# A change to a kernel

A Trainium2 kernel in raw Bass. Each change is traced through the code before it is run; then its result is given, and at the end why.

## The inputs

From the reference program:

~~~python
D_MODEL = 1024
BATCH = 1
SEQ = 512
DEPTH = 1
EPS = 1e-6
NEG_INF = -1e30
FORCE_SCORE = 1e4
N_BRANCH = 3
GMLP_WIDTH = 1024
GMLP_GROUPS = 4
GMLP_GROUP_DIM = GMLP_WIDTH // GMLP_GROUPS
GMLP_CHUNK = 128
NSA_HEADS = 16
NSA_KV_GROUPS = 4
NSA_HEAD_DIM = 64
NSA_HPG = NSA_HEADS // NSA_KV_GROUPS
NSA_Q_WIDTH = NSA_HEADS * NSA_HEAD_DIM
NSA_KV_WIDTH = NSA_KV_GROUPS * NSA_HEAD_DIM
CMP_BLOCK = 32
CMP_STRIDE = 16
CMP_HIDDEN = 256
SEL_BLOCK = 64
SEL_TOP_N = 16
WINDOW = 512
NSA_Q_CHUNK = 64
RNN_WIDTH = 1024
RNN_HEADS = 16
RNN_HEAD_DIM = RNN_WIDTH // RNN_HEADS
CONV_WIDTH = 4
LRU_C = 8.0
D_FF = -(-8 * D_MODEL // (3 * 256)) * 256
IN_SPLITS = (GMLP_WIDTH, GMLP_WIDTH, NSA_Q_WIDTH, 6 * NSA_KV_WIDTH, N_BRANCH * NSA_HEADS, RNN_WIDTH, RNN_WIDTH, N_BRANCH * D_MODEL)
D_IN = sum(IN_SPLITS)
DEPTH_2 = 2
HEAD_DIM = 64
N_HEADS_A = 8
N_HEADS_B = 8
N_KV_HEADS_B = 2
DILATED_BRANCHES = ((128, 1), (512, 4), (2048, 16))
WINDOW_B = 128
REL_BUCKETS = 32
RWKV_HEAD = 64
def setup_inputs(seed=0):
    out = dict(first_inputs(seed))
    for name, value in second_inputs(seed + 1).items():
        if name != "x":
            out[name + "_2"] = value
    return out
def setup_inputs(seed=0):
    import zlib
    import numpy as np
    out = dict(_drawn_inputs(seed))
    spreads = {}
    factors = {'gmlp_ln_b': 2.707,
     'nsa_pe_k': 8.0,
     'rnn_ba': 4.947,
     'rnn_bx': 3.595,
     'attn_sink_2': 8.0,
     'rk_gn_w_2': 2.744,
     'rk_gn_b_2': 6.57,
     'rk_w1_2': 6.127,
     'rk_w2_2': 5.954}
    for name, (base, spread) in spreads.items():
        noise = np.random.default_rng([zlib.crc32(name.encode()), seed]).standard_normal(out[name].shape)
        drawn = base * np.exp(spread * noise) if base else spread * noise
        out[name] = __import__('jax').numpy.asarray(drawn.astype(out[name].dtype))
    for name, factor in factors.items():
        out[name] = (out[name] * factor).astype(out[name].dtype)
    return out
~~~

## The kernel

This version passes the check below. Parts that the changes do not touch are left out, as marked.

~~~python
import math
import numpy as np
import concourse.bass as bass
# ... lines 4 to 9 stand in the diff
P = 128
S = 512
D = 1024
NB = D // P
QT = S // P
# ... lines 15 to 22 left out
HFF = NFF // 2
# ... lines 24 to 26 left out
NH = 16
NCMP = 31
CH = 64
NCH = S // CH
LEVELS = (2, 4, 8, 16, 32)
DECAY = math.exp(-0.5)
# ... lines 33 to 38 stand in the diff
          ("w_rr", "w_rw", "w_rk", "w_ra", "w_rv", "w_rg1"), ("w_ro",), ("w_m110", "w_m210", "w_m111", "w_m211"))
STREAM = [("w_v", 8192), ("w_u", 8192), ("w_q", 8192), ("w_kv", 8192), ("w_vt", 4096),
          ("wk1", 4096), ("wv1", 4096), ("w_xr", 8192), ("w_rg", 8192)]
STREAM += [(f"w_mb{c}", 2 * NB * 1024) for c in range(3)]
# ... lines 43 to 74 left out
    def at(self, *event):
        if self.counting:
            return self.values.get(event)
        return self.values[event]
class Lane:
    def __init__(self, name, e, signals):
        self.name, self.e, self.signals, self.met, self.newest = name, e, signals, {}, None
    def wait_ge(self, mark):
        if mark is None or self.signals.counting:
            return
        sem, value = mark
        if self.met.get(sem.name, 0) < value:
            self.met[sem.name] = value
            self.e.wait_ge(sem, value)
    def up(self, name, *events, by=1):
        s = self.signals
        s.counts[name] = s.counts.get(name, 0) + by
        self.newest = (s.semaphore(name), s.counts[name])
        for event in events:
            s.values[event] = self.newest
        return self.newest[0], by
    def mark(self, *event):
        self.signals.values[event] = self.newest
# ... lines 98 to 105 left out
def memory(nc, I, out):
    g = Core()
    g.I, g.out, g.sig = I, out, Signals(nc)
    g.at = g.sig.at
    base = -(-nc.sbuf_base // 64) * 64
    g.psum = [nc.alloc_psum_tensor(f"bank{i}", [P, 512], F32) for i in range(8)]
    g.bank_of, g.bank_last, g.turn, g.rotating = {}, {}, 0, ROT
    def area(name, at, n, dtype=F32):
        assert at + n <= (nc.sbuf_usable_end - base) // 4, (name, at, n)
        return nc.alloc_sbuf_tensor_at(name, [P, n], dtype, offset=base + 4 * at)[:, :]
    def pair(name, at, n):
        return [area(f"{name}_hi", at, n, F32R), area(f"{name}_lo", at + n, n, F32R)]
    def three(ap, b):
        return ap.rearrange("p (a b) -> p a b", b=b)
    class Shelf:
        def __init__(self, name, at, size):
            self.ap, self.top, self.size = area(name, at, size), 0, size
        def take(self, n):
            a = self.ap[:, self.top:self.top + n]
            self.top += n
            assert self.top <= self.size, (self.top, self.size)
            return a
        def take3(self, a, b):
            return three(self.take(a * b), b)
# ... lines 130 to 134 left out
    END = 53200
# ... lines 136 to 139 left out
    g.vec, at = {}, 0
# ... lines 141 to 143 left out
    g.ident, g.tri, g.ones, g.bd, g.bdm = (k.take(P) for _ in range(5))
    g.eps = k.take(4)
    g.xT = three(area("x", X0, NB * S), S)
    g.split = pair("weights", SLOT0, 3 * UNIT)
    L = Core()
    g.L1 = L
    L.hs = pair("h", W0, NB * S)
    a = Shelf("branches", W0 + 2 * NB * S, 3 * NB * S)
    L.yA, L.yB, L.yC = (a.take3(NB, S) for _ in range(3))
    W1 = W0 + 5 * NB * S
    a = Shelf("gmlp", W1, END - W1)
    L.r = a.take(S)
    L.V = a.take3(QT, D)
    L.lng, L.lnb = a.take(D), a.take(D)
    L.wsT, L.bsB = a.take3(4, P), a.take3(4, P)
    L.row_sums = a.take(QT * 2)
    L.st = three(a.take(QT * 4), 4)
    L.uT = a.take3(NB, S)
    L.q = [L.uT[:, j, :] for j in range(2)]
# ... lines 163 to 174 stand in the diff
    L.kc = a.take(4 * NCMP)
    L.vcS = a.take3(4, 64)
    L.w2 = a.take(4 * 64).rearrange("p (a b c) -> p a b c", a=2, b=2)
    L.cneg = three(a.take(QT * NCMP), NCMP)
# ... lines 179 to 188 stand in the diff
    L.a2 = [a.take(S) for _ in range(2)]
    L.bda, L.bdx = a.take3(NB, P), a.take3(NB, P)
    L.xs = [a.take(S + 3) for _ in range(2)]
    L.c8 = a.take(NB)
    L.sp_t = a.take3(6, NB)
    L.ys = pair("y", W1, NB * S)
    a = Shelf("merge", W1 + 2 * NB * S, END - W1 - 2 * NB * S)
    L.mg = a.take3(NB, S)
    L.rm = a.take(S)
    both = a.take(3 * S)
    L.gt, L.tt = [both[:, j * S:(j + 1) * S] for j in range(2)], both[:, 2 * S:3 * S]
    L.qm = L.gt
# ... lines 201 to 211 left out
    A.oT, A.qT = a.take3(NB, S), a.take3(NB, S)
# ... lines 213 to 225 left out
    A.Pb = [a.take3(QT, S) for _ in range(3)]
    A.PT = [a.take(S) for _ in range(NPT)]
    A.nm = a.take3(3, 8 * QT)
# ... lines 229 to 255 left out
    lent = g.xT.rearrange("p a b -> p (a b)")
# ... lines 257 to 259 left out
    R.X, R.Y = (a.take3(2 * NCH, CH) for _ in range(2))
# ... lines 261 to 291 left out
def bank(g, pe, key, i=None):
    if i is None:
        i = g.turn % g.rotating
        g.turn += 1
    if i in g.bank_last:
        pe.wait_ge(g.at("drained", g.bank_last[i]))
    g.bank_last[i] = key
    g.bank_of[key] = i
    return g.psum[i]
def filled(g, lane, key):
    lane.wait_ge(g.at("filled", key))
    return g.psum[g.bank_of[key]]
# ... lines 304 to 306 left out
def end(g, lane, phase):
    g.sig.values[("end", phase, lane.name)] = lane.newest
# ... lines 309 to 350 left out
def pe_gemm(g, pe, name, kt, blocks, part, ready, reads=False, after=None):
    for nb in blocks:
        key = (name, nb)
        ps = bank(g, pe, key)
# ... lines 355 to 376 left out
def pe_token_gemm(g, pe, name, sets, part, ready):
    for n in range(sets):
        banks = [bank(g, pe, (name, (n, qt))) for qt in range(QT)]
# ... lines 380 to 451 left out
def drain_copy(g, lane, key, dst, src, *events, last=True):
    events = events + ((("drained", key),) if last else ())
    if lane.name == "act":
        return lane.e.activation(dst, src, ACT.Copy).then_inc(*lane.up("act_drained", *events))
    return lane.e.tensor_copy(dst, src).then_inc(*lane.up("dve_drained", *events))
# ... lines 457 to 460 left out
def pe_front(g, pe):
    L = g.L1
# ... lines 463 to 467 left out
    for fb in range(NB):
        ps = bank(g, pe, ("mixed", fb))
        for n in range(QT):
            pe.wait_ge(g.at("ln", n))
            m = pe.e.matmul(ps[:, n * P:(n + 1) * P], L.V[:, n, fb * P:(fb + 1) * P], L.wsT[:, fb // 2, :], start=True, stop=True,
                            skip_group_check=True)
        m.then_inc(*pe.up("pe_mixed", ("filled", ("mixed", fb))))
    end(g, pe, "front")
def act_front(g, act):
    L = g.L1
# ... lines 478 to 485 left out
    for what, i in token_steps("w_v", 2):
# ... lines 487 to 489 left out
        half, qt = i
        act.e.activation(L.V[:, qt, half * 512:half * 512 + 512], filled(g, act, ("w_v", i))[:, :], ACT.Gelu_apprx_tanh,
                         accum_out=L.row_sums[:, 2 * qt + half:2 * qt + half + 1]).then_inc(
            *act.up("act_v", ("v", i), ("drained", ("w_v", i))))
    for qt in range(QT):
# ... lines 495 to 508 left out
    L, st = g.L1, g.L1.st
# ... lines 510 to 518 left out
        for qt in range(QT):
            dve.wait_ge(g.at("v", (half, qt)))
    dve.wait_ge(g.at("ln_consts"))
    for qt in range(QT):
# ... lines 523 to 541 left out
        ps = filled(g, dve, ("mixed", fb))
# ... lines 543 to 548 left out
def pool_front(g, pool):
    L, I = g.L1, g.I
    for dst, src in ((g.vec_t, I["vecs"][:, :]), (g.ident, I["ident"][:, :]), (g.tri, I["tri"][:, :]), (g.bd, I["bd"][:, :])):
# ... lines 552 to 555 left out
    pool.e.dma_start(g.xT, I["xT"].rearrange("(k p) t -> p k t", p=P)).then_inc(*pool.up("x_landed", ("x_loaded",), by=16))
    for dst, src in ((L.lng, I["ln_g"][0, :].partition_broadcast(P)), (L.lnb, I["ln_b"][0, :].partition_broadcast(P)),
                     (L.wsT, I["wsT"].rearrange("p (a b) -> p a b", b=P)),
                     (L.bsB, I["bs"][0, :].partition_broadcast(P).rearrange("p (a b) -> p a b", b=P))):
        pool.e.dma_start(dst, src).then_inc(*pool.up("ln_landed", ("ln_consts",), by=16))
# ... lines 561 to 567 left out
def pe_nsa_in(g, pe):
    L = g.L1
# ... lines 570 to 572 left out
    ps = bank(g, pe, "gates")
# ... lines 574 to 582 left out
    ps = bank(g, pe, "gates_t")
    pe.wait_ge(g.at("drained", "gates"))
    for qt in range(QT):
# ... lines 586 to 588 left out
def kv_parts(L, nb, ps):
    what, half = nb // 2, nb % 2
    out = []
    for gi in range(2):
        grp = 2 * half + gi
        src = ps[64 * gi:64 * gi + 64, :]
        if what < 2:
            dst = (L.kc2, L.vc2)[what]
# ... lines 597 to 603 stand in the diff
    fence(g, act, "front")
    for s in first_units(1):
        act_unit(g, act, s)
    for what, i in gemm_steps("w_q", NB, range(NB)):
        if what == "unit":
            act_unit(g, act, i)
        elif turns(i) == "act":
            act.e.activation(L.qT[:, i, :], filled(g, act, ("w_q", i))[:, :], ACT.Copy, scale=0.125).then_inc(
                *act.up("act_drained", ("drained", ("w_q", i))))
    for what, i in gemm_steps("w_kv", NB, range(8)):
# ... lines 614 to 620 stand in the diff
        if what == "unit":
# ... lines 622 to 627 stand in the diff
    act.e.activation(L.gat, ps[:, 0:192].rearrange("p (a b) -> p a b", b=48), ACT.Sigmoid).then_inc(
        *act.up("act_drained", ("drained", "gates_t")))
    end(g, act, "nsa_in")
def dve_nsa_in(g, dve):
    L = g.L1
    fence(g, dve, "front")
    for what, i in gemm_steps("w_q", NB, range(NB)):
        if what == "unit":
            low_unit(g, dve, i)
        elif turns(i) == "dve":
            dve.e.tensor_scalar(L.qT[:, i, :], filled(g, dve, ("w_q", i))[:, :], 0.125, None, ALU.mult).then_inc(
                *dve.up("dve_drained", ("drained", ("w_q", i))))
    for what, i in gemm_steps("w_kv", NB, range(8)):
# ... lines 641 to 647 stand in the diff
        if what == "unit":
            low_unit(g, dve, i)
        elif turns(i[1]) == "dve":
            drain_copy(g, dve, ("w_vt", i), L.VV[:, i[1], :], filled(g, dve, ("w_vt", i))[:, :])
    low_part(g, dve, "gate_w", L.gw, L.gws)
    drain_copy(g, dve, "gates", L.gT[0:48, :], filled(g, dve, "gates")[0:48, :])
    end(g, dve, "nsa_in")
# ... lines 655 to 666 stand in the diff
    end(g, pool, "nsa_in")
def pe_compress(g, pe):
    L = g.L1
    fence(g, pe, "nsa_in")
    for kind in range(2):
        name = ("wk1", "wv1")[kind]
        src, pv = (L.kc2, L.vc2)[kind], g.vec[("pe_k", "pe_v")[kind]]
        for hb in range(2):
# ... lines 675 to 683 left out
            m.then_inc(*pe.up("pe_raw", ("raw_read", piece), ("filled", ("hid", 2 * kind + hb))))
    ps = bank(g, pe, "kc")
    pe.wait_ge(g.at("w2_loaded"))
    pe.wait_ge(g.at("hidden"))
    for hb in range(2):
        m = pe.e.matmul(ps[0:64, 0:124], L.w2[:, 0, hb, :], L.hid[:, hb, 0:124], start=hb == 0, stop=hb == 1, skip_group_check=True)
    m.then_inc(*pe.up("pe_cmp", ("filled", "kc")))
    ps = bank(g, pe, "vc")
    for grp in range(4):
        for hb in range(2):
            m = pe.e.matmul(ps[0:NCMP, grp * 64:grp * 64 + 64], L.hid[:, 2 + hb, grp * NCMP:(grp + 1) * NCMP], L.w2[:, 1, hb, :],
                            start=hb == 0, stop=hb == 1, skip_group_check=True)
# ... lines 696 to 709 stand in the diff
    for c in range(4):
        ps = filled(g, act, ("hid", c))
        act.e.activation(L.peb[:, c:c + 1], ps[:, 128:129], ACT.Copy).then_inc(*act.up("act_peb"))
        act.wait_ge(act.newest)
# ... lines 714 to 756 stand in the diff
    pool.e.dma_start(L.w2, I["w_cmp2"].rearrange("p (a b c) -> p a b c", a=2, b=2)).then_inc(
# ... lines 758 to 885 stand in the diff
    pe_gemm(g, pe, "w_xr", NB, range(NB), part_of(L.hs), lambda nb, k: ())
    pe.wait_ge(g.at("diagonals"))
    for nb in range(NB):
        for j, w in enumerate((L.bda, L.bdx)):
            ps = bank(g, pe, ("ri", nb, j))
            pe.wait_ge(g.at("conv", nb))
            pe.e.matmul(ps[:, :], w[:, nb, :], L.xc[:, nb, :], start=True, stop=True, skip_group_check=True).then_inc(
# ... lines 893 to 895 left out
def act_rglru(g, act):
    L = g.L1
# ... lines 898 to 901 left out
    act.e.activation(L.sp_t[:, 1, :], L.sp_t[:, 0, :], ACT.Exp).then_inc(*act.up("act_lam", ("lam_exp",)))
    for what, i in gemm_steps("w_xr", NB, range(NB)):
# ... lines 904 to 909 left out
        act.e.activation(L.xs[i % 2][:, 3:S + 3], filled(g, act, ("w_xr", i))[:, :], ACT.Copy).then_inc(
            *act.up("act_xs", ("xs", i), ("drained", ("w_xr", i))))
    for nb in range(NB):
        for j, (dst, bias) in enumerate(((L.rr, "rnn_ba"), (L.ii, "rnn_bx"))):
            act.e.activation(dst[:, nb, :], filled(g, act, ("ri", nb, j))[:, :], ACT.Sigmoid, bias=g.vec[bias][:, nb:nb + 1]).then_inc(
                *act.up("act_ri", ("ri", nb), ("drained", ("ri", nb, j))))
    act_decays(g, act, range(4))
    for what, i in gemm_steps("w_rg", NB, range(NB)):
# ... lines 918 to 920 left out
        act.e.activation(L.gl[:, i, :], filled(g, act, ("w_rg", i))[:, :], ACT.Gelu_apprx_tanh).then_inc(
            *act.up("act_rg", ("rg", i), ("drained", ("w_rg", i))))
# ... lines 923 to 930 left out
    L = g.L1
# ... lines 932 to 938 left out
    L = g.L1
# ... lines 940 to 967 left out
    L = g.L1
# ... lines 969 to 978 left out
    L = g.L1
# ... lines 980 to 1014 left out
    L, I = g.L1, g.I
# ... lines 1016 to 1023 left out
    for dst, name in ((L.bda, "rnn_wa"), (L.bdx, "rnn_wx")):
        for par in range(2):
# ... lines 1026 to 1030 left out
    L = g.L1
# ... lines 1032 to 1043 left out
    L = g.L1
# ... lines 1045 to 1060 left out
        src = (L.yB, L.yC, L.mg)[c]
# ... lines 1062 to 1078 left out
    L = g.L1
# ... lines 1080 to 1100 left out
        src = (L.yB, L.yC, L.mg)[c]
# ... lines 1102 to 1115 left out
    L = g.L1
# ... lines 1117 to 1187 left out
def dve_ffn(g, dve):
# ... lines 1189 to 1192 left out
    for j in range(2):
        name = f"w_fi{j}"
        for what, i in gemm_steps(name, NB, range(2 * HFF)):
# ... lines 1196 to 1198 left out
            elif i % 2 == 1:
                ps = filled(g, dve, (name, i))
                dve.wait_ge(g.at("silu", j, nb))
                if nb >= 2 or j:
                    before = (j, nb - 2) if nb >= 2 else (j - 1, HFF - 2 + (nb + HFF) % 2)
# ... lines 1204 to 1220 left out
def pe_attn_in(g, pe):
# ... lines 1222 to 1227 left out
    for half in range(2):
        ps = bank(g, pe, ("bv", half))
        pe.e.matmul(ps[0:16, :], A.tab[0:32, :], A.oh[0:32, half * 512:half * 512 + 512], start=True, stop=True,
                    skip_group_check=True).then_inc(*pe.up("pe_bias", ("filled", ("bv", half))))
# ... lines 1232 to 1235 left out
    ps = bank(g, pe, "vb")
    for qt in range(QT):
# ... lines 1238 to 1242 left out
    for qt in range(QT):
        ps = bank(g, pe, ("va", qt))
# ... lines 1245 to 1272 left out
    for qt in (1, 3):
# ... lines 1274 to 1301 left out
    for qt in (0, 2):
# ... lines 1303 to 1305 left out
    A, I = g.A, g.I
    fence(g, pool, "ffn")
    for dst, src in ((A.oh[0:32, :], I["onehot"][:, :]), (A.tab[0:32, :], I["rel_table"][:, :]),
                     (A.sink, I["sink"][0, :].partition_broadcast(P))):
# ... lines 1310 to 1326 left out
def pe_attn_scores(g, pe, h):
    A = g.A
    K = A.kT[:, h % 2, h // 2, :] if h < 8 else A.kb[:, h % 2, (h - 8) // 4, :]
    for qt in range(QT):
        a0, a1 = keys(h, qt)
        ps = bank(g, pe, ("ascore", h, qt))
        pe.e.matmul(ps[:, 0:a1 - a0], A.qT[:, h // 2, qt * P:(qt + 1) * P], K[:, a0:a1], start=True, stop=True,
                    skip_group_check=True).then_inc(*pe.up("pe_score", ("filled", ("ascore", h, qt))))
        yield
def pe_attn_values(g, pe, h, o):
    A = g.A
    def value(kt):
        _, a0, a1 = queries(h, kt)
        b0 = 64 * (h % 2)
        V = A.VA[:, kt, h * 64:h * 64 + 64] if h < 8 else A.VB[:, kt, (h - 8) // 4 * 64:(h - 8) // 4 * 64 + 64]
        pe.wait_ge(g.at("apt", h, kt))
        if kt == 0 and h % 2 == 0:
            bank(g, pe, ("ao", h // 2), 6 + (h // 2) % 2)
        pe.e.matmul(o[b0:b0 + 64, a0:a1], V, A.PT[(4 * h + kt) % NPT][:, a0:a1], start=kt == 0, stop=kt == QT - 1,
                    skip_group_check=True).then_inc(*pe.up("pe_value", ("apt_read", h, kt)))
    pe.wait_ge(g.at("aweights", h))
    for kt in range(QT):
        qs, _, _ = queries(h, kt)
        ps = bank(g, pe, ("apt", h, kt))
        for qt in qs:
            m = pe.e.transpose(ps[:, qt * P:(qt + 1) * P], A.Pb[h % 3][:, qt, kt * P:(kt + 1) * P], g.ident)
        m.then_inc(*pe.up("pe_pt", ("filled", ("apt", h, kt))))
        if kt == QT - 1:
            pe.mark("aweights_read", h)
        yield
        if kt > 0:
            value(kt - 1)
# ... lines 1359 to 1370 stand in the diff
        alternate(pe_attn_scores(g, pe, h))
    for h in range(NH):
        o = g.psum[6 + (h // 2) % 2]
        alternate(pe_attn_scores(g, pe, h + 2) if h + 2 < NH else iter(()), pe_attn_values(g, pe, h, o))
    end(g, pe, "attn")
def act_attn_exps(g, act, h):
    A, buf = g.A, h % 3
    m = A.nm[:, buf, :].rearrange("p (c q) -> p c q", q=QT)
    for qt in range(QT):
        yield
    act.wait_ge(g.at("amaximum", h))
    for qt in range(QT):
        a0, a1 = keys(h, qt)
        pb = A.Pb[buf][:, qt, a0:a1]
        act.e.activation(pb, pb, ACT.Exp, bias=m[:, 1, qt:qt + 1], accum_out=m[:, 2, qt:qt + 1]).then_inc(
            *act.up("act_exp", ("aexp", h)))
    if h >= 8:
        act.e.activation(m[:, 3, :], m[:, 1, :], ACT.Exp, bias=A.sink[:, h - 8:h - 7]).then_inc(*act.up("act_exp", ("aexp", h)))
def act_attn_values(g, act, h):
    A = g.A
    for kt in range(QT):
        _, a0, a1 = queries(h, kt)
# ... lines 1393 to 1395 left out
        drain_copy(g, act, ("apt", h, kt), A.PT[(4 * h + kt) % NPT][:, a0:a1], filled(g, act, ("apt", h, kt))[:, a0:a1], ("apt", h, kt))
        yield
def act_attn(g, act):
# ... lines 1399 to 1402 left out
    for h in range(NH):
        alternate(act_attn_exps(g, act, h + 2) if h + 2 < NH else iter(()), act_attn_values(g, act, h))
        if h % 2 == 1:
            drain_copy(g, act, ("ao", h // 2), A.oT[:, h // 2, :], filled(g, act, ("ao", h // 2))[:, :])
    end(g, act, "attn")
def dve_attn_scores(g, dve, h):
    A, buf = g.A, h % 3
    m = A.nm[:, buf, :].rearrange("p (c q) -> p c q", q=QT)
    for qt in range(QT):
        a0, a1 = keys(h, qt)
        n, off, pb = a1 - a0, 384 - qt * P + a0, A.Pb[buf][:, qt, a0:a1]
        ps = filled(g, dve, ("ascore", h, qt))
# ... lines 1415 to 1420 left out
        dve.e.tensor_reduce(m[:, 0, qt:qt + 1], pb, AX.X, ALU.max).then_inc(*dve.up("dve_maximum"))
# ... lines 1422 to 1425 left out
        dve.e.tensor_tensor(m[:, 0, :], m[:, 0, :], A.sink[:, h - 8:h - 7].broadcast_to((P, QT)), ALU.max).then_inc(*dve.up("dve_maximum"))
        dve.wait_ge(dve.newest)
    dve.e.tensor_scalar(m[:, 1, :], m[:, 0, :], -1.0, None, ALU.mult).then_inc(*dve.up("dve_maximum", ("amaximum", h)))
def dve_attn_weights(g, dve, h):
    A, buf = g.A, h % 3
# ... lines 1431 to 1433 left out
        dve.e.tensor_tensor(m[:, 2, :], m[:, 2, :], m[:, 3, :], ALU.add).then_inc(*dve.up("dve_weights"))
# ... lines 1435 to 1437 left out
    for qt in range(QT):
        pb = A.Pb[buf][:, qt, slice(*keys(h, qt))]
        dve.e.tensor_scalar(pb, pb, m[:, 4, qt:qt + 1], None, ALU.mult).then_inc(*dve.up("dve_weights", ("aweights", h)))
# ... lines 1441 to 1452 left out
    A, I = g.A, g.I
# ... lines 1454 to 1456 left out
    for dst, src in ((A.mA, I["maskA"][:, :]), (A.mB, I["maskB"][:, :])):
# ... lines 1458 to 1462 left out
        src = bass.AP(tensor=sc.tensor, offset=sc.offset + h * 1024, ap=[[1, P], [1, 896]])
# ... lines 1464 to 1536 left out
    M, nm = g.M[layer], f"mlp{layer}"
# ... lines 1538 to 1562 left out
    M, nm = g.M[layer], f"mlp{layer}"
# ... lines 1564 to 1585 left out
    M, nm = g.M[layer], f"mlp{layer}"
# ... lines 1587 to 1592 left out
MIXES = ((0, "w_rr", NB), (1, "w_rw", 1), (2, "w_rk", NB), (4, "w_ra", 1), (3, "w_rv", NB), (5, "w_rg1", 2))
# ... lines 1594 to 1701 left out
    for _ in range(n):
# ... lines 1703 to 1707 left out
    ps = bank(g, pe, ("kk2", b))
# ... lines 1709 to 1714 left out
        ps = bank(g, pe, ("decay_in", b, d))
        pe.e.matmul(ps[:, :], R.wd[b % 2][own, 0, :], lw[own], start=True, stop=True, skip_group_check=True).then_inc(
            *pe.up("pe_head", ("filled", ("decay_in", b, d))))
        ps = bank(g, pe, ("rate_in", b, d))
# ... lines 1719 to 1734 left out
    act.e.activation(R.kk, R.kk, ACT.Exp, scale=-0.5).then_inc(*act.up("act_head", ("kk_inverse", b)))
    yield
    for d in range(2):
        at = slice(8 * d + b, 8 * d + b + 1)
# ... lines 1739 to 1763 left out
    act.e.activation(R.sg, R.sg, ACT.Exp, scale=DECAY).then_inc(*act.up("act_head", ("e2", b)))
# ... lines 1765 to 1769 left out
    ps = filled(g, dve, ("kk2", b))
# ... lines 1771 to 1838 left out
        ps = bank(g, pe, (name, b, d))
# ... lines 1840 to 1873 left out
        ps = bank(g, pe, ("x", b, 0, d))
# ... lines 1875 to 1906 left out
        ps = bank(g, pe, ("g1", b, d))
# ... lines 1908 to 1913 left out
    def block(name, dst, d, level=None):
        key = (name, b, d) if level is None else (name, b, level, d)
# ... lines 1916 to 1962 left out
        ps = filled(g, dve, ("bonus", b, e))
        dst = (R.kT, R.vT)[e][:, b, :]
# ... lines 1965 to 2021 left out
    before, answer = (packed(small[:, j * P:(j + 1) * P]) for j in range(2))
    change = packed(change[:, 0:P])
    for i in range(NCH):
        at = [(d, (i, NCH - 1 - i)[d]) for d in range(2)]
# ... lines 2026 to 2067 left out
    before, answer = (packed(g.psum[4][:, j * P:(j + 1) * P]) for j in range(2))
# ... lines 2069 to 2092 left out
        ps = bank(g, pe, ("variance", b, d))
# ... lines 2094 to 2099 left out
        ps = bank(g, pe, ("o_gate", b, d))
# ... lines 2101 to 2123 left out
        act.e.activation(R.sq, R.sq, ACT.Exp, scale=-0.5).then_inc(*act.up("act_tail", ("o_root", b, d)))
# ... lines 2125 to 2139 left out
        ps = filled(g, dve, ("o_gate", b, d))
# ... lines 2141 to 2175 left out
    R, I = g.R, g.I
    fence(g, pool, "rwkv_in")
    for dst, src in ((R.lm, I["levels"].rearrange("p (d l a) -> p d l a", d=2, l=6)),
                     (R.mM, I["maskM"].rearrange("p (d a t) -> p d a t", d=2, a=2)),
                     (R.eye, I["eyes"][:, 0:CH]), (R.centre, I["eyes"][:, CH:P]), (R.rm, I["starts"][0, :].partition_broadcast(P))):
# ... lines 2181 to 2262 left out
    dve_rwkv_out(g, dve)
    dve_mlp(g, dve, 1)
def pool_program(g, pool):
# ... lines 2266 to 2272 stand in the diff
    pool_attn_in(g, pool)
    pool_attn(g, pool)
    pool_attn_out(g, pool)
# ... lines 2276 to 2280 left out
def sp_scan(g, sp):
    R = g.R
    src = g.I["rk2"].rearrange("p (a n) -> p a n", a=4)
    def load(b, name, dst, a):
        sp.e.dma_start(dst[b % 2], src[:, a:a + 2, b * P:(b + 1) * P]).then_inc(*sp.up(f"{name}_landed{b % 2}", (name, b), by=16))
# ... lines 2286 to 2300 left out
    for s, (_, piece, _) in enumerate(SPLIT):
# ... lines 2302 to 2351 left out
    end = np.arange(NCMP)[None, None, :] * 16 + 31
# ... lines 2353 to 2372 left out
def _layout(x):
# ... lines 2374 to 2387 left out
    br = [a[n][0] for n in ("w_br_a", "w_br_b", "w_br_c")]
    for c in range(3):
        parts = [_fm(mg[:, c * D:(c + 1) * D]).reshape(P, NB, 1024), _fm(br[c]).reshape(P, NB, 1024)]
# ... lines 2391 to 2420 left out
    src = {"g_pre_mix": "g_pre_mix", "g_post_mix": "g_post_mix", "g_pre_ffn": "g_pre_ffn", "g_post_ffn": "g_post_ffn",
           "conv_w": "rnn_conv_w", "conv_b": "rnn_conv_b", "rnn_ba": "rnn_ba", "rnn_bx": "rnn_bx",
           "rnn_lam": "rnn_lam", "pe_k": "nsa_pe_k", "pe_v": "nsa_pe_v", "norm_g": "norm_g_2",
           "mu_prev": "rk_mu_prev_2", "mu_next": "rk_mu_next_2", "k_k": "rk_k_k_2", "k_a": "rk_k_a_2",
           "r_k": "rk_r_k_2", "gn_w": "rk_gn_w_2", "gn_b": "rk_gn_b_2", "w0": "rk_w0_2", "a0": "rk_a0_2"}
# ... lines 2426 to 2440 left out
~~~

## The check

Each version is built for the chip and then run in the instruction-level simulator with its race detector on. The run must end, and the outputs must be finite and agree with the reference within bounds. A version can fail by a data race, a semaphore race, a deadlock, NaN or inf, wrong values, a read of memory that it has not written, or a refusal by the build. The simulator fills memory that was never written with NaN and refuses most reads of bytes that still belong to an earlier tile.

## Change 1, to the kernel above

~~~diff
--- before.py
+++ after.py
@@ -4,6 +4,7 @@
 from concourse import mybir
 F32 = mybir.dt.float32
 F32R = mybir.dt.float32r
+BF16 = mybir.dt.bfloat16
 ALU = mybir.AluOpType
 ACT = mybir.ActivationFunctionType
 AX = mybir.AxisListType
@@ -33,6 +34,9 @@
 ROT = 6
 SCAN_ROT = 4
 NPT = 5
+NSA_AT = (0, 128, 384, 768)
+NSA_WIDE = 1280
+NSA_SLOTS = 12
 RAW = ("wk1", "wv1", "w_vb", "w_va")
 GROUPS = (("w_v", "w_u"), ("w_q", "w_kv", "w_vt"), ("w_xr", "w_rg"), ("w_mb0", "w_mb1", "w_mb2", "w_o"),
           ("w_fi0", "w_fo0", "w_fi1", "w_fo1"), ("w_a2",), ("w_ao",), ("w_m100", "w_m200", "w_m101", "w_m201"),
@@ -163,12 +167,16 @@
     L.sqs = L.yA[:, 0:2, :].rearrange("p a b -> p (a b)")
     a = Shelf("nsa", W1, END - W1)
     L.qT = a.take3(NB, S)
-    L.ks, L.kw = (a.take(8 * S).rearrange("p (h g s) -> p h g s", h=2, g=4) for _ in range(2))
+    L.ks, L.kw = (a.take3(4, S) for _ in range(2))
     L.kc2, L.vc2 = L.yC[:, 0:4, :], L.yC[:, 4:8, :]
     L.VV = a.take3(QT, S)
     L.gat = a.take3(QT, 48)
     L.gw, L.gT = L.yB[:, 0, 0:NB * 48], L.yB[:, 1, :]
     L.gws = pair("gate_w", W0 + 3 * NB * S + 2 * S, NB * 48)
+    L.Pb = [a.take(NSA_WIDE) for _ in range(3)]
+    L.PT = [a.take(S)]
+    L.maskb, L.identb = (area(name, W1 + a.top + 64 * j, P, BF16) for j, name in enumerate(("nsa_mask", "nsa_ident")))
+    assert W1 + a.top + 128 <= END
     a = Shelf("nsa_heads", SLOT0, 6 * UNIT)
     L.hid = a.take3(4, P)
     L.peb = a.take(4)
@@ -179,10 +187,12 @@
     L.rv = a.take(1)
     L.Pc = L.yC[:, 0:4, :].rearrange("p a b -> p (a b)")[:, 0:QT * 16 * NCMP].rearrange(
         "p (q h n) -> p q h n", q=QT, n=NCMP)
-    L.sm = three(a.take(3 * 8), 8)
-    L.Pb = [a.take3(QT, S), L.yC[:, 4:8, :], g.xT[:, 0:4, :]]
-    L.PT = [a.take(S) for _ in range(NPT)]
-    L.nm = a.take3(3, 4 * QT)
+    L.sm = a.take(QT * 3 * 16).rearrange("p (q c h) -> p q c h", c=3, h=16)
+    L.nm = a.take(3 * 8 * QT).rearrange("p (n h q c) -> p n h q c", n=3, h=2, c=4)
+    lent = g.xT.rearrange("p a b -> p (a b)")
+    L.Pb += [lent[:, j * NSA_WIDE:(j + 1) * NSA_WIDE] for j in range(3)]
+    L.PT += [L.yC[:, j, :] for j in range(4, 8)] + [a.take(S) for _ in range(7)]
+    L.PC = [a.take(S), L.hid.rearrange("p a b -> p (a b)")]
     a = Shelf("rglru", W1, END - W1)
     L.xc, L.ii = a.take3(NB, S), a.take3(NB, S)
     L.rr, L.gl = g.xT, L.yC
@@ -597,7 +607,7 @@
             out += [(dst[0:64, grp, :], src), (dst[64:128, grp, 0:S - 1], src[:, 1:S])]
         else:
             dst = (L.ks, L.kw)[what - 2]
-            out += [(dst[0:64, 0, grp, :], src), (dst[64:128, 1, grp, :], src)]
+            out += [(dst[0:64, grp, :], src), (dst[64:128, grp, :], src)]
     return out
 def act_nsa_in(g, act):
     L = g.L1
@@ -614,7 +624,6 @@
         if what == "unit":
             act_unit(g, act, i)
         elif turns(i) == "act":
-            act.wait_ge(g.at("zeros"))
             for n, (dst, src) in enumerate(kv_parts(L, i, filled(g, act, ("w_kv", i)))):
                 drain_copy(g, act, ("w_kv", i), dst, src, last=n == 3)
     for what, i in token_steps("w_vt", 1):
@@ -622,6 +631,8 @@
             act_unit(g, act, i)
         elif turns(i[1]) == "act":
             drain_copy(g, act, ("w_vt", i), L.VV[:, i[1], :], filled(g, act, ("w_vt", i))[:, :])
+    for dst, src in ((L.maskb, g.tri), (L.identb, g.ident)):
+        act.e.activation(dst, src, ACT.Copy).then_inc(*act.up("act_masks", ("nsa_masks",)))
     act.wait_ge(g.at("gate_w_loaded"))
     high_part(g, act, "gate_w", L.gw, L.gws)
     ps = filled(g, act, "gates_t")
@@ -641,7 +652,6 @@
         if what == "unit":
             low_unit(g, dve, i)
         elif turns(i) == "dve":
-            dve.wait_ge(g.at("zeros"))
             for n, (dst, src) in enumerate(kv_parts(L, i, filled(g, dve, ("w_kv", i)))):
                 drain_copy(g, dve, ("w_kv", i), dst, src, last=n == 3)
     for what, i in token_steps("w_vt", 1):
@@ -655,12 +665,6 @@
 def pool_nsa_in(g, pool):
     L = g.L1
     fence(g, pool, "front")
-    for q in (L.ks, L.kw):
-        pool.wait_ge(pool.newest)
-        pool.e.memset(q[0:64, 1], 0.0).then_inc(*pool.up("pool_zero"))
-        pool.wait_ge(pool.newest)
-        pool.e.memset(q[64:128, 0], 0.0).then_inc(*pool.up("pool_zero", ("zeros",)))
-    pool.wait_ge(g.at("zeros"))
     pool.e.dma_start(L.gw, g.I["w_gate"][:, :]).then_inc(*pool.up("gate_w_landed", ("gate_w_loaded",), by=16))
     for s in first_units(1):
         low_unit(g, pool, s)
@@ -696,14 +700,13 @@
     m.then_inc(*pe.up("pe_cmp", ("filled", "vc")))
     pe.wait_ge(g.at("kc_ready"))
     for qt in range(QT):
-        for par in range(2):
-            b0 = 64 * par
-            ps = bank(g, pe, ("cmp", qt, par))
-            for hh in range(8):
-                h = 2 * hh + par
-                m = pe.e.matmul(ps[:, hh * NCMP:(hh + 1) * NCMP], L.qT[b0:b0 + 64, hh, qt * P:(qt + 1) * P],
-                                L.kc[b0:b0 + 64, (h // 4) * NCMP:(h // 4 + 1) * NCMP], start=True, stop=True, skip_group_check=True)
-            m.then_inc(*pe.up("pe_cmp", ("filled", ("cmp", qt, par))))
+        banks = [bank(g, pe, ("cmp", qt, par)) for par in range(2)]
+        for hh in range(8):
+            for par in range(2):
+                rows = slice(64 * par, 64 * par + 64)
+                m = pe.e.matmul(banks[par][:, hh * NCMP:(hh + 1) * NCMP], L.qT[rows, hh, qt * P:(qt + 1) * P],
+                                L.kc[rows, (hh // 2) * NCMP:(hh // 2 + 1) * NCMP], start=True, stop=True, skip_group_check=True)
+        m.then_inc(*pe.up("pe_cmp", ("filled", ("cmp", qt, 0)), ("filled", ("cmp", qt, 1))))
 def act_compress(g, act):
     L = g.L1
     fence(g, act, "nsa_in")
@@ -714,43 +717,46 @@
         act.e.activation(L.hid[:, c, 0:124], ps[:, 0:124], ACT.Gelu_apprx_tanh, bias=L.peb[:, c:c + 1]).then_inc(
             *act.up("act_hidden", ("hidden",), ("drained", ("hid", c))))
     for qt in range(QT):
-        for par in range(2):
-            pc = L.Pc[:, qt, par::2, :]
-            act.wait_ge(g.at("cmp_shifted", qt, par))
-            act.e.activation(pc, pc, ACT.Exp).then_inc(*act.up("act_cmp_exp", ("cmp_exp", qt, par)))
+        act.wait_ge(g.at("cmp_shifted", qt))
+        act.e.activation(L.Pc[:, qt], L.Pc[:, qt], ACT.Exp).then_inc(*act.up("act_cmp_exp", ("cmp_exp", qt)))
 def dve_compress(g, dve):
     L, sm = g.L1, g.L1.sm
-    gv = L.gat.rearrange("p q (h c) -> p q h c", c=3)
     fence(g, dve, "nsa_in")
     ps = filled(g, dve, "kc")
     drain_copy(g, dve, "kc", L.kc[0:64, :], ps[0:64, 0:124], last=False)
     drain_copy(g, dve, "kc", L.kc[64:128, :], ps[0:64, 0:124])
     drain_copy(g, dve, "vc", L.vcS[0:NCMP, :, :], filled(g, dve, "vc")[0:NCMP, 0:256].rearrange("p (a b) -> p a b", b=64), ("kc_ready",))
     dve.wait_ge(g.at("cneg_loaded"))
-    for qt in range(QT):
-        for par in range(2):
-            ps = filled(g, dve, ("cmp", qt, par))
-            pc = L.Pc[:, qt, par::2, :]
-            dve.e.tensor_tensor(pc, ps[:, 0:8 * NCMP].rearrange("p (a b) -> p a b", b=NCMP),
-                                L.cneg[:, qt, :].unsqueeze(1).broadcast_to((P, 8, NCMP)), ALU.add).then_inc(
-                *dve.up("dve_drained", ("drained", ("cmp", qt, par))))
+    for qt in range(QT + 1):
+        if qt < QT:
+            pc = L.Pc[:, qt]
+            for par in range(2):
+                ps = filled(g, dve, ("cmp", qt, par))
+                dve.e.tensor_tensor(pc[:, par::2, :], ps[:, 0:8 * NCMP].rearrange("p (a b) -> p a b", b=NCMP),
+                                    L.cneg[:, qt, :].unsqueeze(1).broadcast_to((P, 8, NCMP)), ALU.add).then_inc(
+                    *dve.up("dve_drained", ("drained", ("cmp", qt, par))))
             dve.wait_ge(dve.newest)
-            dve.e.tensor_reduce(sm[:, 0, :], pc, AX.X, ALU.max).then_inc(*dve.up("dve_cmp"))
+            dve.e.tensor_reduce(sm[:, qt, 0, :], pc, AX.X, ALU.max).then_inc(*dve.up("dve_cmp"))
             dve.wait_ge(dve.newest)
-            dve.e.tensor_tensor(pc, pc, sm[:, 0, :].unsqueeze(2).broadcast_to((P, 8, NCMP)), ALU.subtract).then_inc(
-                *dve.up("dve_cmp", ("cmp_shifted", qt, par)))
-            dve.wait_ge(g.at("cmp_exp", qt, par))
-            dve.e.tensor_reduce(sm[:, 1, :], pc, AX.X, ALU.add).then_inc(*dve.up("dve_cmp"))
-            dve.wait_ge(dve.newest)
-            dve.e.reciprocal(sm[:, 2, :], sm[:, 1, :]).then_inc(*dve.up("dve_cmp"))
-            dve.wait_ge(dve.newest)
-            dve.e.tensor_tensor(sm[:, 2, :], sm[:, 2, :], gv[:, qt, par::2, 0], ALU.mult).then_inc(*dve.up("dve_cmp"))
-            dve.wait_ge(dve.newest)
-            if qt == 0:
-                dve.e.tensor_scalar(sm[:, 2, :], sm[:, 2, :], L.rv, None, ALU.mult).then_inc(*dve.up("dve_cmp"))
-                dve.wait_ge(dve.newest)
-            dve.e.tensor_tensor(pc, pc, sm[:, 2, :].unsqueeze(2).broadcast_to((P, 8, NCMP)), ALU.mult).then_inc(
-                *dve.up("dve_cmp", ("cmp_weights",)))
+            dve.e.tensor_tensor(pc, pc, sm[:, qt, 0, :].unsqueeze(2).broadcast_to((P, 16, NCMP)), ALU.subtract).then_inc(
+                *dve.up("dve_cmp", ("cmp_shifted", qt)))
+        if qt:
+            dve_compress_weights(g, dve, qt - 1)
+def dve_compress_weights(g, dve, qt):
+    L, pc, sm = g.L1, g.L1.Pc[:, qt], g.L1.sm[:, qt]
+    gv = L.gat.rearrange("p q (h c) -> p q h c", c=3)
+    dve.wait_ge(g.at("cmp_exp", qt))
+    dve.e.tensor_reduce(sm[:, 1, :], pc, AX.X, ALU.add).then_inc(*dve.up("dve_cmp"))
+    dve.wait_ge(dve.newest)
+    dve.e.reciprocal(sm[:, 2, :], sm[:, 1, :]).then_inc(*dve.up("dve_cmp"))
+    dve.wait_ge(dve.newest)
+    dve.e.tensor_tensor(sm[:, 2, :], sm[:, 2, :], gv[:, qt, :, 0], ALU.mult).then_inc(*dve.up("dve_cmp"))
+    dve.wait_ge(dve.newest)
+    if qt == 0:
+        dve.e.tensor_scalar(sm[:, 2, :], sm[:, 2, :], L.rv, None, ALU.mult).then_inc(*dve.up("dve_cmp"))
+        dve.wait_ge(dve.newest)
+    dve.e.tensor_tensor(pc, pc, sm[:, 2, :].unsqueeze(2).broadcast_to((P, 16, NCMP)), ALU.mult).then_inc(
+        *dve.up("dve_cmp", ("cmp_weights",)))
 def pool_compress(g, pool):
     L, I = g.L1, g.I
     fence(g, pool, "nsa_in")
@@ -758,128 +764,188 @@
         *pool.up("w2_landed", ("w2_loaded",), by=16))
     pool.e.dma_start(L.cneg, I["cneg"].rearrange("p (a b) -> p a b", b=NCMP)).then_inc(*pool.up("cneg_landed", by=16))
     pool.e.dma_start(L.rv, I["rowvalid"][:, :]).then_inc(*pool.up("cneg_landed", ("cneg_loaded",), by=16))
-NSA_JOBS = [(h, br) for h in range(NH) for br in range(2)]
+    end(g, pool, "compress")
+NSA_JOBS = [(hh, br) for hh in range(NB) for br in range(2)]
+SCORE_SETS = ((0, 2), (1,), (3,))
+WEIGHT_SETS = ((0,), (1, 3), (2,))
+def side_by_side(blocks, width):
+    at = 0
+    for q in blocks:
+        yield q, at
+        at += width(q)
+def score_blocks(i):
+    return side_by_side(SCORE_SETS[i], lambda qt: (qt + 1) * P)
+def weight_blocks(i):
+    return side_by_side(WEIGHT_SETS[i], lambda kt: S - kt * P)
+def nsa_weights(g, n, par):
+    return g.L1.Pb[2 * (n % 3) + par]
+def pt_slot(g, n, i, par):
+    return g.L1.PT[(6 * n + 2 * i + par) % NSA_SLOTS]
 def pe_nsa_scores(g, pe, n):
-    L, (h, br) = g.L1, NSA_JOBS[n]
-    K = (L.ks, L.kw)[br][:, h % 2, h // 4, :]
-    for qt in range(QT):
-        w = (qt + 1) * P
-        ps = bank(g, pe, ("score", n, qt))
-        pe.e.matmul(ps[:, 0:w], L.qT[:, h // 2, qt * P:(qt + 1) * P], K[:, 0:w], start=True, stop=True,
-                    skip_group_check=True).then_inc(*pe.up("pe_score", ("filled", ("score", n, qt))))
+    L, (hh, br) = g.L1, NSA_JOBS[n]
+    K = (L.ks, L.kw)[br][:, hh // 2, :]
+    for i in range(3):
+        banks = [bank(g, pe, ("score", n, i, par)) for par in range(2)]
+        for qt, at in score_blocks(i):
+            w = (qt + 1) * P
+            for ps in banks:
+                pe.e.matmul(ps[:, at + w - P:at + w], L.identb, L.maskb, start=at == 0, stop=False, skip_group_check=True)
+            for par, ps in enumerate(banks):
+                rows = slice(64 * par, 64 * par + 64)
+                m = pe.e.matmul(ps[:, at:at + w], L.qT[rows, hh, qt * P:(qt + 1) * P], K[rows, 0:w], start=False, stop=True,
+                                skip_group_check=True)
+        m.then_inc(*pe.up("pe_score", ("filled", ("score", n, i, 0)), ("filled", ("score", n, i, 1))))
+        yield
 def pe_nsa_values(g, pe, n, o):
-    L, (h, br) = g.L1, NSA_JOBS[n]
-    grp, b0, buf = h // 4, 64 * (h % 2), n % 3
-    pe.wait_ge(g.at("weights", n))
-    for kt in range(QT):
-        ps = bank(g, pe, ("pt", n, kt))
-        for qt in range(kt, QT):
-            m = pe.e.transpose(ps[:, qt * P:(qt + 1) * P], L.Pb[buf][:, qt, kt * P:(kt + 1) * P], g.ident)
-        m.then_inc(*pe.up("pe_pt", ("filled", ("pt", n, kt))))
-    pe.mark("weights_read", n)
-    for kt in range(QT):
-        pe.wait_ge(g.at("pt", n, kt))
-        pe.e.matmul(o[b0:b0 + 64, kt * P:S], L.VV[:, kt, br * 256 + grp * 64:br * 256 + grp * 64 + 64],
-                    L.PT[pt_slot(n, kt)][:, kt * P:S], start=False, stop=kt == QT - 1 and br == 1, skip_group_check=True).then_inc(
-            *pe.up("pe_value", ("pt_read", n, kt)))
-def pt_slot(n, kt):
-    return pt_turn(n, kt) % NPT
-def pt_turn(n, kt):
-    return 9 * (n // 2) + (0 if kt is None else 1 + 4 * (n % 2) + kt)
-def pt_before(n, kt):
-    t = pt_turn(n, kt) - NPT
-    if t < 0:
-        return None
-    h, r = t // 9, t % 9
-    return (2 * h, None) if r == 0 else (2 * h + (r - 1) // 4, (r - 1) % 4)
-def pe_nsa_compressed(g, pe, h, o, first):
-    L, b0 = g.L1, 64 * (h % 2)
-    if first:
-        bank(g, pe, ("o", h // 2), 6 + (h // 2) % 2)
-    ps = bank(g, pe, ("cpt", h))
+    L, (hh, br) = g.L1, NSA_JOBS[n]
+    def value(i):
+        for par in range(2):
+            pe.wait_ge(g.at("pt", n, i, par))
+        for kt, at in weight_blocks(i):
+            V = L.VV[:, kt, br * 256 + hh // 2 * 64:br * 256 + hh // 2 * 64 + 64]
+            for par in range(2):
+                m = pe.e.matmul(o[64 * par:64 * par + 64, kt * P:S], V, pt_slot(g, n, i, par)[:, at:at + S - kt * P], start=False,
+                                stop=i == 2 and br == 1, skip_group_check=True)
+        m.then_inc(*pe.up("pe_value", ("pt_read", n, i)))
+    if br == 0:
+        pe_nsa_compressed(g, pe, hh, o)
+    pe.wait_ge(g.at("weights_low", n))
+    pe.wait_ge(g.at("weights_high", n))
+    for i in range(3):
+        for par in range(2):
+            ps = bank(g, pe, ("pt", n, i, par))
+            for kt, at in weight_blocks(i):
+                for qt in range(kt, QT):
+                    m = pe.e.transpose(ps[:, at + (qt - kt) * P:at + (qt - kt + 1) * P],
+                                       nsa_weights(g, n, par)[:, NSA_AT[qt] + kt * P:NSA_AT[qt] + (kt + 1) * P], g.ident)
+            m.then_inc(*pe.up("pe_pt", ("filled", ("pt", n, i, par))))
+        if i == 2:
+            pe.mark("weights_read", n)
+        yield
+        if i:
+            value(i - 1)
+    value(2)
+    if br == 1:
+        pe.mark("filled", ("o", hh))
+def pe_nsa_compressed(g, pe, hh, o):
+    L = g.L1
+    bank(g, pe, ("o", hh), 6 + hh % 2)
     pe.wait_ge(g.at("cmp_weights"))
-    for qt in range(QT):
-        m = pe.e.transpose(ps[0:NCMP, qt * P:(qt + 1) * P], L.Pc[:, qt, h, :], g.ident)
-    m.then_inc(*pe.up("pe_pt", ("filled", ("cpt", h))))
-    pe.wait_ge(g.at("pt", 2 * h, None))
-    pe.e.matmul(o[b0:b0 + 64, :], L.vcS[0:NCMP, h // 4, :], L.PT[pt_slot(2 * h, None)][0:NCMP, :], start=True, stop=False,
-                skip_group_check=True).then_inc(*pe.up("pe_value", ("pt_read", 2 * h, None)))
+    for par in range(2):
+        ps = bank(g, pe, ("cpt", hh, par))
+        for qt in range(QT):
+            m = pe.e.transpose(ps[0:NCMP, qt * P:(qt + 1) * P], L.Pc[:, qt, 2 * hh + par, :], g.ident)
+        m.then_inc(*pe.up("pe_pt", ("filled", ("cpt", hh, par))))
+    for par in range(2):
+        pe.wait_ge(g.at("cpt", hh, par))
+        m = pe.e.matmul(o[64 * par:64 * par + 64, :], L.vcS[0:NCMP, hh // 2, :], L.PC[par][0:NCMP, :], start=True, stop=False,
+                        skip_group_check=True)
+    m.then_inc(*pe.up("pe_value", ("cpt_read", hh)))
+def alternate(*parts):
+    parts = list(parts)
+    while parts:
+        for q in list(parts):
+            if next(q, parts) is parts:
+                parts.remove(q)
 def pe_nsa(g, pe):
-    pe_nsa_scores(g, pe, 0)
-    pe_nsa_scores(g, pe, 1)
-    for n, (h, br) in enumerate(NSA_JOBS):
-        if n + 2 < len(NSA_JOBS):
-            pe_nsa_scores(g, pe, n + 2)
-        o = g.psum[6 + (h // 2) % 2]
-        if br == 0:
-            pe_nsa_compressed(g, pe, h, o, h % 2 == 0)
-        pe_nsa_values(g, pe, n, o)
-        if h % 2 == 1 and br == 1:
-            pe.mark("filled", ("o", h // 2))
+    pe.wait_ge(g.at("nsa_masks"))
+    for n in range(2):
+        alternate(pe_nsa_scores(g, pe, n))
+    for n, (hh, br) in enumerate(NSA_JOBS):
+        o = g.psum[6 + hh % 2]
+        alternate(pe_nsa_scores(g, pe, n + 2) if n + 2 < len(NSA_JOBS) else iter(()), pe_nsa_values(g, pe, n, o))
     end(g, pe, "nsa")
 def act_nsa_exps(g, act, n):
-    L, buf = g.L1, n % 3
-    for qt in range(QT):
-        w, m = (qt + 1) * P, L.nm[:, buf, 4 * qt:4 * qt + 4]
-        act.wait_ge(g.at("maximum", n, qt))
-        act.e.activation(L.Pb[buf][:, qt, 0:w], filled(g, act, ("score", n, qt))[:, 0:w], ACT.Exp, bias=m[:, 0:1],
-                         accum_out=m[:, 1:2]).then_inc(*act.up("act_exp", ("exp", n), ("drained", ("score", n, qt))))
-def pt_copy(g, lane, n, kt):
-    L, before = g.L1, pt_before(n, kt)
-    if before:
-        lane.wait_ge(g.at("pt_read", *before))
-    rows, c0 = (slice(0, NCMP), 0) if kt is None else (slice(0, P), kt * P)
-    key = ("cpt", n // 2) if kt is None else ("pt", n, kt)
-    drain_copy(g, lane, key, L.PT[pt_slot(n, kt)][rows, c0:S], filled(g, lane, key)[rows, c0:S], ("pt", n, kt))
+    for i in range(3):
+        for par in range(2):
+            ps = filled(g, act, ("score", n, i, par))
+            for qt, at in score_blocks(i):
+                w, m = (qt + 1) * P, g.L1.nm[:, n % 3, par, qt, :]
+                act.wait_ge(g.at("maximum", n, par, qt))
+                act.e.activation(nsa_weights(g, n, par)[:, NSA_AT[qt]:NSA_AT[qt] + w], ps[:, at:at + w], ACT.Exp, bias=m[:, 0:1],
+                                 accum_out=m[:, 1:2]).then_inc(*act.up("act_exp", ("exp", n), ("drained", ("score", n, i, par))))
+        yield
+def pt_copy(g, lane, n, i, par):
+    if n >= 2:
+        lane.wait_ge(g.at("pt_read", n - 2, i))
+    w = (512, 512, 256)[i]
+    key = ("pt", n, i, par)
+    drain_copy(g, lane, key, pt_slot(g, n, i, par)[:, 0:w], filled(g, lane, key)[:, 0:w], key)
+def cpt_copy(g, lane, n, par):
+    hh, br = NSA_JOBS[n]
+    if br == 0:
+        if hh:
+            lane.wait_ge(g.at("cpt_read", hh - 1))
+        key = ("cpt", hh, par)
+        drain_copy(g, lane, key, g.L1.PC[par][0:NCMP, :], filled(g, lane, key)[0:NCMP, :], key)
+def act_nsa_values(g, act, n):
+    L, (hh, br) = g.L1, NSA_JOBS[n]
+    cpt_copy(g, act, n, 1)
+    pt_copy(g, act, n, 0, 0)
+    pt_copy(g, act, n, 0, 1)
+    yield
+    pt_copy(g, act, n, 1, 0)
+    if br == 0 and hh:
+        drain_copy(g, act, ("o", hh - 1), L.yB[:, hh - 1, :], filled(g, act, ("o", hh - 1))[:, :])
+    yield
 def act_nsa(g, act):
     L = g.L1
-    act_nsa_exps(g, act, 0)
-    act_nsa_exps(g, act, 1)
-    for n, (h, br) in enumerate(NSA_JOBS):
-        if n + 2 < len(NSA_JOBS):
-            act_nsa_exps(g, act, n + 2)
-        for kt in (1, 3):
-            pt_copy(g, act, n, kt)
-        if h % 2 == 1 and br == 1:
-            drain_copy(g, act, ("o", h // 2), L.yB[:, h // 2, :], filled(g, act, ("o", h // 2))[:, :])
+    for n in range(2):
+        alternate(act_nsa_exps(g, act, n))
+    for n in range(len(NSA_JOBS)):
+        alternate(act_nsa_exps(g, act, n + 2) if n + 2 < len(NSA_JOBS) else iter(()), act_nsa_values(g, act, n))
+    drain_copy(g, act, ("o", NB - 1), L.yB[:, NB - 1, :], filled(g, act, ("o", NB - 1))[:, :])
     end(g, act, "nsa")
 def dve_nsa_maxima(g, dve, n):
-    L, buf = g.L1, n % 3
-    for qt in range(QT):
-        w, m = (qt + 1) * P, L.nm[:, buf, 4 * qt:4 * qt + 4]
-        ps = filled(g, dve, ("score", n, qt))
-        dve.e.tensor_tensor(ps[:, qt * P:(qt + 1) * P], ps[:, qt * P:(qt + 1) * P], g.tri, ALU.add).then_inc(*dve.up("dve_causal"))
-        dve.wait_ge(dve.newest)
-        if n >= 3:
-            dve.wait_ge(g.at("weights_read", n - 3))
-        dve.e.tensor_reduce(m[:, 0:1], ps[:, 0:w], AX.X, ALU.max, negate=True).then_inc(*dve.up("dve_maximum", ("maximum", n, qt)))
+    for i in range(3):
+        for par in range(2):
+            ps = filled(g, dve, ("score", n, i, par))
+            if n >= 3:
+                dve.wait_ge(g.at("weights_read", n - 3))
+            for qt, at in score_blocks(i):
+                dve.e.tensor_reduce(g.L1.nm[:, n % 3, par, qt, 0:1], ps[:, at:at + (qt + 1) * P], AX.X, ALU.max, negate=True).then_inc(
+                    *dve.up("dve_maximum", ("maximum", n, par, qt)))
+        yield
 def dve_nsa_weights(g, dve, n):
-    L, (h, br), buf = g.L1, NSA_JOBS[n], n % 3
-    gv = L.gat.rearrange("p q (h c) -> p q h c", c=3)
-    m = L.nm[:, buf, :].rearrange("p (q c) -> p q c", c=4)
+    L, (hh, br) = g.L1, NSA_JOBS[n]
+    gv = L.gat.rearrange("p q (h c) -> p h q c", c=3)
+    m = L.nm[:, n % 3]
     dve.wait_ge(g.at("exp", n))
-    dve.e.reciprocal(m[:, :, 2:3], m[:, :, 1:2]).then_inc(*dve.up("dve_weights"))
+    dve.e.reciprocal(m[:, :, :, 2], m[:, :, :, 1]).then_inc(*dve.up("dve_weights"))
     dve.wait_ge(dve.newest)
-    dve.e.tensor_tensor(m[:, :, 3:4], m[:, :, 2:3], gv[:, :, h, 1 + br:2 + br], ALU.mult).then_inc(*dve.up("dve_weights"))
+    dve.e.tensor_tensor(m[:, :, :, 3], m[:, :, :, 2], gv[:, 2 * hh:2 * hh + 2, :, 1 + br], ALU.mult).then_inc(
+        *dve.up("dve_weights", ("factors", n)))
     dve.wait_ge(dve.newest)
-    for qt in range(QT):
-        w = (qt + 1) * P
-        dve.e.tensor_scalar(L.Pb[buf][:, qt, 0:w], L.Pb[buf][:, qt, 0:w], m[:, qt, 3:4], None, ALU.mult).then_inc(
-            *dve.up("dve_weights", ("weights", n)))
+    for qt in range(2):
+        for par in range(2):
+            q = nsa_weights(g, n, par)[:, NSA_AT[qt]:NSA_AT[qt] + (qt + 1) * P]
+            dve.e.tensor_scalar(q, q, m[:, par, qt, 3:4], None, ALU.mult).then_inc(*dve.up("dve_weights", ("weights_low", n)))
+def dve_nsa_values(g, dve, n):
+    cpt_copy(g, dve, n, 0)
+    yield
+    pt_copy(g, dve, n, 1, 1)
+    yield
+    pt_copy(g, dve, n, 2, 0)
+    pt_copy(g, dve, n, 2, 1)
+    yield
 def dve_nsa(g, dve):
-    dve_nsa_maxima(g, dve, 0)
-    dve_nsa_maxima(g, dve, 1)
+    for n in range(2):
+        alternate(dve_nsa_maxima(g, dve, n))
     dve_nsa_weights(g, dve, 0)
-    for n, (h, br) in enumerate(NSA_JOBS):
+    for n in range(len(NSA_JOBS)):
         if n + 1 < len(NSA_JOBS):
             dve_nsa_weights(g, dve, n + 1)
-        if n + 2 < len(NSA_JOBS):
-            dve_nsa_maxima(g, dve, n + 2)
-        if br == 0:
-            pt_copy(g, dve, n, None)
-        for kt in (0, 2):
-            pt_copy(g, dve, n, kt)
+        alternate(dve_nsa_maxima(g, dve, n + 2) if n + 2 < len(NSA_JOBS) else iter(()), dve_nsa_values(g, dve, n))
     end(g, dve, "nsa")
+def pool_nsa(g, pool):
+    for n in range(len(NSA_JOBS)):
+        pool.wait_ge(g.at("factors", n))
+        for qt in (3, 2):
+            for par in range(2):
+                q = nsa_weights(g, n, par)[:, NSA_AT[qt]:NSA_AT[qt] + (qt + 1) * P]
+                pool.e.tensor_scalar(q, q, g.L1.nm[:, n % 3, par, qt, 3:4], None, ALU.mult).then_inc(
+                    *pool.up("pool_weights", ("weights_high", n)))
+    end(g, pool, "nsa")
 def pe_rglru(g, pe):
     L = g.L1
     fence(g, pe, "nsa")
@@ -1359,12 +1425,6 @@
     value(QT - 1)
     if h % 2 == 1:
         pe.mark("filled", ("ao", h // 2))
-def alternate(*parts):
-    parts = list(parts)
-    while parts:
-        for q in list(parts):
-            if next(q, parts) is parts:
-                parts.remove(q)
 def pe_attn(g, pe):
     fence(g, pe, "attn_in")
     for h in range(2):
@@ -2266,7 +2326,7 @@
     pool_front(g, pool)
     pool_nsa_in(g, pool)
     pool_compress(g, pool)
-    end(g, pool, "nsa")
+    pool_nsa(g, pool)
     pool_rglru(g, pool)
     pool_merge(g, pool)
     pool_ffn(g, pool)
~~~

### Trace

1. The hunks in order.
- `BF16`, `NSA_AT`, `NSA_WIDE` and `NSA_SLOTS` are added.
- `ks`/`kw` shrink from 8·512 to 4·512 floats each. The "nsa" shelf gains `Pb[0..2]` (3·1280), `PT[0]` and two bf16 areas.
- "nsa_heads" gets a larger `sm` and `nm`, seven `PT` and one `PC`. `xT` lends `Pb[3..5]`, `yC[4:8]` lends `PT[1..4]`, and `hid` becomes `PC[1]`.
- `kv_parts` fills both 64-row halves. The zero memsets and `zeros` waits go.
- act writes `maskb`/`identb` under `nsa_masks`.
- Compress works on both parities at once, with DVE one `qt` ahead.
- The NSA loop handles head pairs. The mask becomes a matmul, two score blocks share a bank, Pool scales `qt` 3 and 2, and rows are interleaved by `alternate`.
- `pool_nsa` replaces `end(g, pool, "nsa")`.

2. Space. "nsa_heads" drops `Pb[0]`, five `PT` and small arrays, 24+2048+2560+48 = 4680 floats, and takes 192+96+3584+512 = 4384, so it shrinks. "nsa" goes from 4096+8192+2048+192 = 14528 to 14784, plus 128 for the bf16 areas: 384 floats of growth. `W0` is left out, so the total against `END` cannot be formed. Each bf16 area is 256 bytes, and `64 * j` floats separate them exactly. `lent` uses 3840 of 4096.

3. Do all new reads have a writer? Each `w_kv` block gives two groups with two destinations, four copies, matching `last=n == 3`. So `ks`/`kw` rows 0-63 and 64-127 are both written in full and the zeros are not needed. `maskb` and `identb` are written before `nsa_masks`, which PE awaits at the top of `pe_nsa`. The act read of `g.tri` follows `fence(g, act, "front")`; the load's own wait is left out.

4. Does the mask accumulate correctly? Set (0,2): the mask goes to columns 0:128 with `start=at == 0` true, clearing the bank's bits, and the score adds there. For qt 2, `at` = 128 and w = 384: the mask hits 384:512 with clear bits and overwrites. The score then overwrites 128:384 and adds at 384:512. Sets (1,) and (3,) mask 128:256 and 384:512 first with start. The PSUM page of the Trainium skill states this overwrite-or-add rule. The operands are bf16 pairs and then fp32 pairs, each legal, with fp32 output. The two 64-row tiles go to different banks, so the row-tile rule is kept.

5. Compress. `h // 4` for h = 2hh+par is hh//2, as written. DVE runs add, max and subtract for qt, then weights for qt-1 after `cmp_exp`. On the last trip, qt = 4, only weights(3) runs. `sm[:, qt]` separates the trips. Eight banks rotate over six, each drained by a DVE add before reuse. `cmp_weights` ends at the last multiply.

6. Banks and deadlock, n = 0. Scores 0 and 1 take six banks each. PE then issues score(2,0) on b0,b1, cpt on b2,b3, pt(0,0) on b4,b5, score(2,1) on b0,b1, pt(0,1) on b2,b3, score(2,2) on b4,b5 and pt(0,2) on b0,b1. Score(2,1) needs exps(2) i=0, which act runs before `cpt_copy`. DVE runs maxima(2) i=0 before its own `cpt_copy`. Score(2,2) needs act's two pt(0,0) copies. Pt(0,2) needs exps(2) i=1, and that needs maxima i=1, which DVE reaches after cpt. No cycle here.

7. Middle and last trips. n = 1: score(3,0) needs both pt(0,1) copies, one act and one DVE. Pt(1,0) needs exps(2) i=2, act's third round. Score(3,1) needs DVE's pt(0,2) copies, finished before its n = 1 trip. n = 2 repeats the n = 0 relation. At 14 and 15 scores are empty and pt(14,2) reuses cpt's banks, drained. The `("o", hh-1)` drain in trip 2hh follows value(2) of trip 2hh-1, while compressed(hh) takes the other bank of 6 and 7. Act drains o(7) after the loop.

8. Buffer reuse. `pt_slot` repeats every two jobs: n=2,i=0 uses slots 0,1 after `pt_read(0,0)`. `Pb` repeats every three. maxima(3) awaits `weights_read(0)`, marked after the i = 2 transposes, which themselves awaited `weights_low` and `weights_high`; exps(3) follows maximum(3). This also protects Pool's read of `nm[..., 3]` before weights(3) rewrites it. `PC` waits `cpt_read(hh-1)`. `hid` and `vc2` were last read by PE before the cpt and pt fills that the copies await, and matmuls complete in program order by the tensor-engine page.

9. Pool and shapes. DVE scales qt 0,1 (columns 0:384), Pool 2,3 (384:1280), disjoint. `factors` follows DVE's own `exp` wait, so Pool sees act's data; all its operands are SBUF. `m[:, :, :, 3]` and `gv[:, 2*hh:2*hh+2, :, 1+br]` are both [P,2,4]. PT widths 512, 384+128 and 256 agree with `(512, 512, 256)`. In `o` the compressed matmuls start each 64-row half over all 512 columns before values add.

10. Bank sharing between readers. For set (0,2), DVE reduces qt 0 and then qt 2 of one bank, while act awaits only `maximum(n, par, 0)` before reading columns 0:128. Nothing orders act's read against DVE's second read. The PSUM page counts even read-read pairs on one bank and quadrant as a collision on silicon. Both accesses only read, so the bytes do not race in the usual sense. Whether the simulator's detector reports a read pair is not shown.

11. Weighing. Waits, slots and numbers close. `end(g, pool, "nsa")` is kept after the Pool work, so `fence(g, pe, "nsa")` can cover it. The riskiest new memory write is exps(n) into reused `Pb`, closed by `dve.wait_ge(g.at("weights_read", n - 3))`. The open risks are the two-reader bank of step 10 and the unformed "nsa" total. The forecast is a pass, with a bank conflict as the first alternative.

Verdict before the run: it passes the check (chance of passing: 66 in 100).

### Result

The version failed with a data race.

~~~text
PsumBankConflict: PSUM bank conflict (core 0): Activation READ(bank0) and the earlier DVE READ(bank0) both use PSUM bank 0, partitions 0-31, and nothing orders them: the earlier instruction is DVE instruction #146 and engine Activation is only synchronized with DVE instructions through #145.
Prior Instruction I-24050 : DVE TensorReduce out=[dt.float32@nsa_heads_63_set+1477:[[6144, 128], [1, 1]]] in=[dt.float32@bank0_set+128:[[512, 128], [1, 384]]] op=AluOpType.max axis=AxisListType.X negate=True  update:S[dve_maximum]++1
Current Instruction I-20350 : ACT Activation wait:S[dve_maximum]>=1 out=[dt.float32@nsa_58_set+10432:[[15328, 128], [1, 128]], dt.float32@nsa_heads_63_set+1470:[[6144, 128], [1, 1]]] in=[dt.float32@bank0_set:[[512, 128], [1, 128]], dt.float32@nsa_heads_63_set+1469:[[6144, 128], [1, 1]], 1, 0] func=ActivationFunctionType.Exp  update:S[act_exp]++1
~~~

## Trying a fix

Step 10 found this fault. The message's bank0 readers are the Activation on [0:128], waiting `dve_maximum>=1`, and the later DVE reduce on [128:512], #146. The repair makes the exp wait for the set's last maximum. No other printed bank has readers on both engines.

~~~diff
--- before.py
+++ after.py
@@ -862,5 +862,5 @@
             for qt, at in score_blocks(i):
                 w, m = (qt + 1) * P, g.L1.nm[:, n % 3, par, qt, :]
-                act.wait_ge(g.at("maximum", n, par, qt))
+                act.wait_ge(g.at("maximum", n, par, SCORE_SETS[i][-1]))
                 act.e.activation(nsa_weights(g, n, par)[:, NSA_AT[qt]:NSA_AT[qt] + w], ps[:, at:at + w], ACT.Exp, bias=m[:, 0:1],
                                  accum_out=m[:, 1:2]).then_inc(*act.up("act_exp", ("exp", n), ("drained", ("score", n, i, par))))
~~~

For sets of one block the wait is unchanged. For (0, 2) act now waits for the reduce of qt 2, so both DVE reads of the bank precede both exps. DVE issues the two reduces back to back with nothing from act between them, so no cycle arises, and no count or space changes. The remaining risk is a fault later in the rewritten loop, or in the left-out lines, which the early stop hid. A pass is likelier than not. Chance of passing: 76 in 100.

The patched version passed the check.

The run confirms that the missing order on the score banks was what stopped the check and that no later fault trips it; the patched version was not run on a chip. The patch cures the fault: for set (0, 2) the exp of `qt` 0 now follows the reduce of `qt` 2. It gives up only the overlap of those two reads, which was the conflict itself, and keeps the packing. The try's sentence that no other printed bank has readers on both engines is false: DVE and act both read the banks of sets (1,) and (3,) too. Each of those holds one block, and its exp waits for its only maximum, so the reads there were already ordered.

## Why change 1 failed

The deciding rule comes from the PSUM page of the Trainium skill, and the message applies it: two engines may not touch one bank and quadrant at once, reads included. The page measured ScalarE and VectorE reads colliding on 20 of 20 executes, with mostly wrong data for colliding reads.

The earlier kernel gave each `("score", n, qt)` its own bank, and its maximum was DVE's last access there.

The trace in hindsight. Step 10 found the exact pair and then let it go: "Both accesses only read, so the bytes do not race in the usual sense. Whether the simulator's detector reports a read pair is not shown." It left open whether the check reports a read pair, and the forecast was still a pass, although the page cited in the same step counts read pairs as collisions. With (0, 2) in one bank and a wait for `qt` 0 alone, the missing order is certain from the printed code.

Step 11 then weighed this certain hazard as merely an open risk, and its "Waits, slots and numbers close" contradicts step 10.

The recounts of steps 2, 6 and 7 hold: 4680 and 4384 floats, 14784 plus 128, and the bank turns. The "nsa" total left open in steps 2 and 11 is no fault: the message prints a row of 15328 floats for that area against 14912 used. The patched version leaves the space unchanged and passes.

To carry over. When a change packs several blocks into one PSUM bank, check that every access by one engine is ordered against every access by another engine to the same bank and quadrant. A wait for a block's own result leaves the other engine's later blocks in that bank unordered. Two unordered reads by ScalarE and VectorE already count as a conflict.
